# A change to a kernel

A Trainium2 kernel in Tile. Each change is traced through the code before it is run; then its result is given, and at the end why.

## The inputs

From the reference program:

~~~python
D_MODEL = 1024
BATCH = 1
SEQ = 512
DEPTH = 2
POOL_GROUPS = 4
POOL_WINDOWS = (2, 4, 8, 16)
POOL_WIDTH = 3 * D_MODEL // 8
POOL_GROUP_DIM = POOL_WIDTH // POOL_GROUPS
CONV_WIDTH = 3 * D_MODEL // 8
HEAD_DIM = 64
DIL_CONFIGS = ((128, 1), (512, 4), (2048, 16))
HEADS_PER_GROUP = 4
ATTN_HEADS = HEADS_PER_GROUP * len(DIL_CONFIGS)
ATTN_WIDTH = ATTN_HEADS * HEAD_DIM
ATTN_OUT_WIDTH = HEADS_PER_GROUP * HEAD_DIM
ROT_DIM = HEAD_DIM // 4
ROPE_THETA = 500000.0
QUERY_BLOCK = 128
N_BRANCHES = 3
IN_SPLITS = (POOL_WIDTH, CONV_WIDTH, CONV_WIDTH, CONV_WIDTH, ATTN_WIDTH, ATTN_WIDTH, ATTN_WIDTH, N_BRANCHES * D_MODEL)
IN_WIDTH = POOL_WIDTH + 3 * CONV_WIDTH + 3 * ATTN_WIDTH + N_BRANCHES * D_MODEL
MEM_LEN = 256
MEM_HEADS = 4
MEM_HEAD_DIM = D_MODEL // 8
MEM_WIDTH = MEM_HEADS * MEM_HEAD_DIM
D_FF = ((8 * D_MODEL // 3 + 127) // 128) * 128
CONV_K = 3
RMS_EPS = 1e-6
GRID_W = 64
CTX_LEN = 256
ROPE_THETA_2 = 10000.0
NORM_EPS = 1e-6
NEG_INF = -1e30
C_V = 64
def setup_inputs(seed=0):
    out = dict(first_inputs(seed))
    for name, value in second_inputs(seed + 1).items():
        if name != "x":
            out[name + "_2"] = value
    return out
def setup_inputs(seed=0):
    import zlib
    import numpy as np
    out = dict(_drawn_inputs(seed))
    spreads = {}
    factors = {'ada_b_2': 5.683,
     'norm_g_2': 3.206,
     'ab_sink_2': 64.0,
     'diff_lambda_2': 8.0,
     'diff_subln_g_2': 8.0,
     'mla_q_norm_g_2': 8.0,
     'mla_kv_norm_g_2': 7.593}
    for name, (base, spread) in spreads.items():
        noise = np.random.default_rng([zlib.crc32(name.encode()), seed]).standard_normal(out[name].shape)
        drawn = base * np.exp(spread * noise) if base else spread * noise
        out[name] = jnp.asarray(drawn.astype(out[name].dtype))
    for name, factor in factors.items():
        out[name] = (out[name] * factor).astype(out[name].dtype)
    return out
~~~

## The kernel

This version passes the check below. Parts that the changes do not touch are left out, as marked.

~~~python
import math
from contextlib import ExitStack
import numpy as np
import concourse.bass as bass
import concourse.tile as tile
from concourse import mybir
from concourse.masks import make_identity
from concourse._compat import with_exitstack
F32 = mybir.dt.float32
R = mybir.dt.float32r
BF = mybir.dt.bfloat16
I32 = mybir.dt.int32
# ... lines 13 to 16 left out
P = 128
S = 512
D = 1024
KC = D // P
DEPTH = 2
NF = 22
# ... lines 23 to 50 left out
    for _ in gen:
        pass
class Net:
    def __init__(self, tc, ctx, I, out):
        self.tc, self.nc, self.I, self.out = tc, tc.nc, I, out
# ... lines 56 to 58 left out
        self.ident = self.const.tile([P, P], F32, name="ident")
# ... lines 60 to 64 left out
    def pool(self, ctx, name, bufs=1, **kw):
        return ctx.enter_context(self.tc.tile_pool(name=name, bufs=bufs, reuse_waits="tile", **kw))
# ... lines 67 to 71 left out
        self.psum_pools(self.ringctx, ps=4)
    def psum(self, tag="ps"):
        pool, n = self.banks[tag]
        return pool.tile([P, 2, 512] if tag in ("ps", "S") else [P, 512], F32, name=tag, bufs=n)
    def copy(self, out, in_, scale=1.0):
        return self.nc.scalar.activation(out, in_, AF.Copy, scale=scale)
    def sub(self, out, a, b):
        return self.nc.vector.tensor_tensor(out, a, b, op=ALU.subtract)
    def split(self, hi, lo, src):
        self.copy(hi, src)
        self.sub(lo, src, f32(hi))
    def split_scaled(self, hi, lo, src, s):
        self.copy(hi, src, scale=s)
        self.nc.vector.scalar_tensor_tensor(lo, src, s, f32(hi), op0=ALU.mult, op1=ALU.subtract)
    def wload(self, src, pool=None):
        n = src.shape[1]
        pool = pool or self.wp
        raw = self.rawp.tile([P, 1024], F32, name="raw")
        hi = pool.tile([P, 1024], R, name="whi")
        lo = pool.tile([P, 1024], R, name="wlo")
        self.nc.sync.dma_start(raw[:, :n], src)
        self.split(hi[:, :n], lo[:, :n], raw[:, :n])
        return hi, lo
    def mm3(self, ps, l, r, first, last):
        mm = self.nc.tensor.matmul
        mm(ps, lhsT=l[0], rhs=r[0], start=first, stop=False)
        mm(ps, lhsT=l[0], rhs=r[1], start=False, stop=False)
        mm(ps, lhsT=l[1], rhs=r[0], start=False, stop=last)
# ... lines 100 to 120 left out
        ps = self.psum("ps" if "ps" in self.banks else "S")
        for kc in range(KC):
# ... lines 123 to 127 left out
    def prenorm(self, x, g, hT, t, shift=None, quick=False):
        h = self.big.tile([P, D], F32, name="big")
        r = self.rstd(x, junk=h.bitcast(BF))
        self.nc.vector.scalar_tensor_tensor(h, x, r, g, op0=ALU.mult, op1=ALU.mult)
        if shift is not None:
            (self.nc.vector if quick else self.nc.gpsimd).tensor_tensor(h, h, shift, op=ALU.add)
        self.to_T(h, hT, t)
    def postnorm(self, x, y, g, psum=False, last=False):
        stt = self.nc.vector.scalar_tensor_tensor
        r = self.rstd(y)
        yg = self.yg.tile([P, D], F32, name="yg")
        if psum and not last:
            stt(yg, y, r, g, op0=ALU.mult, op1=ALU.mult)
            self.nc.gpsimd.tensor_tensor(x, x, yg, op=ALU.add)
            return
        (self.nc.vector if last else self.nc.gpsimd).tensor_tensor(yg, y, g, op=ALU.mult)
        stt(x, yg, r, x, op0=ALU.mult, op1=ALU.add)
    def new_hT(self):
        return (self.hp.tile([P, KC, S], R, name="hThi"), self.hp.tile([P, KC, S], R, name="hTlo"))
    def new_hC(self):
        return (self.hcp.tile([P, KC, 256], R, name="hChi"), self.hcp.tile([P, KC, 256], R, name="hClo"))
    def lead1(self, name, l):
# ... lines 150 to 175 stand in the diff
            self.mm3(ps, (unit[0][:, c : c + w], unit[1][:, c : c + w]), (hT[0][:, kc, :n], hT[1][:, kc, :n]),
                     first and i == 0, last and i == len(kcs) - 1)
    def out_part(self, acts, wsrc, tiles, yps, first, last, epi):
        units = [self.wload(w) for w in wsrc]
# ... lines 180 to 188 left out
    def out_tiles(self, acts, units, tiles, epi):
        for t in tiles:
            ps = self.psum()
            for i, (a, u) in enumerate(zip(acts, units)):
                for hf in range(2):
                    c = slice(hf * 512, hf * 512 + 512)
                    self.mm3(ps[:, hf], self.at(a, t), (u[0][:, c], u[1][:, c]), i == 0, i == len(acts) - 1)
            epi(t, ps.rearrange("p a b -> p (a b)"))
# ... lines 197 to 202 left out
    def spill_x(self, write=True):
        d = self.xd.rearrange("(t p) d -> t p d", p=P)
        for t in range(4):
            if write:
                self.nc.sync.dma_start(d[t], self.x[t])
        self.xctx.close()
        return d if write else self.I["x"].rearrange("(j b) d -> b j d", b=4)
    def open_xc(self):
        self.xcctx = ExitStack()
        pool = self.pool(self.xcctx, "xc", side="right")
        self.xc = [pool.tile([P, D], F32, name=f"xc{t}") for t in range(2)]
# ... lines 214 to 216 left out
        nc, I = self.nc, self.I
# ... lines 218 to 251 left out
    def consts1(self):
        nc, I, c = self.nc, self.I, self.c1
        self.mask0 = c.tile([P, 7 * P], BF, name="mask0")
        self.mask12 = c.tile([P, 2 * P], BF, name="mask12")
        with self.tc.tile_pool(name="masktmp", bufs=1) as tp:
            m = tp.tile([P, 9 * P], F32, name="m")
            nc.sync.dma_start(m, I["mask1"])
            nc.vector.tensor_copy(self.mask0, m[:, : 7 * P])
            nc.vector.tensor_copy(self.mask12, m[:, 7 * P :])
        self.poolc = c.tile([P, 3, 2, 17], F32, name="poolc")
        nc.sync.dma_start(self.poolc, I["poolc"])
# ... lines 263 to 268 stand in the diff
            for kc in range(nk):
                w, k = ws[kc // 2], kc % 2
                self.mm3(ps, (hi[:, kc], lo[:, kc]),
                         (w[0][:, k * n : k * n + n], w[1][:, k * n : k * n + n]), kc == 0, kc == nk - 1)
                yield 1.27 * n
            evac(t, ps)
    def pipeline(self, items, fill, ns):
        for i in range(len(items) + 3):
            for d in (0, 2, 1, 3):
                if 0 <= i - d < len(items) and items[i - d][d] is not None:
                    items[i - d][d]()
            fill.run(ns)
    def ptile(self):
        self.turn = (self.turn + 1) % 3
        return self.yg.tile([P, D], F32, name="yg") if self.turn == 2 else self.big.tile([P, D], F32, name="big")
# ... lines 284 to 304 left out
        PT = self.ptp.tile([P, 6, P], F32, name="PT")[:, :nk]
# ... lines 306 to 318 left out
        nk = PTs[0].shape[1]
# ... lines 320 to 323 left out
        nc, W = self.nc, self.I["w_qkv"]
        tt = nc.vector.tensor_tensor
        for w, name in enumerate("qk"):
            tok = self.work.tile([P, 4, 384], F32, name="tok")
# ... lines 328 to 351 left out
    def items1(self, p, g, fill, oT):
        mm = self.nc.tensor.matmul
        sh = {}
        out = []
        def item(b, h):
# ... lines 357 to 373 left out
                st["P"], r = self.exps(st["s"], st["nm"], 768)
                self.norm_probs(st["P"], r)
            def tr():
                sh[b, h] = self.probs_T(st["P"], 6)
            def pv():
# ... lines 379 to 385 left out
                if b == 3:
                    self.copy(oT, sh["o"])
            return (qk, soft, tr, pv if h else None)
        return [item(b, h) for b in range(4) for h in range(2)]
    def shifts(self, dst, src, k):
        if k in (1, 2):
            return [(dst[:, k:4, :], src[:, 0 : 4 - k, :]), (dst[:, 0:k, 1:], src[:, 4 - k : 4, : P - 1])]
        j = k // 4
        return [(dst[:, :, j:], src[:, :, : P - j])]
    def conv3(self, c, u, w):
        nc = self.nc
        nc.scalar.activation(c, u, AF.Identity, scale=w[:, 2:3])
        for k in (1, 2):
            for d, s in self.shifts(c, u, k):
                nc.vector.scalar_tensor_tensor(d, s, w[:, 2 - k : 3 - k], d, op0=ALU.mult, op1=ALU.add)
    def conv_branch(self, l, hT, bT):
        nc, I = self.nc, self.I
        cw = self.work.tile([P, 3, 3], F32, name="cw")
        nc.sync.dma_start(cw, I["conv_b_w"][l])
        four = lambda ap: ap.rearrange("p (b j) -> p b j", b=4)
        for c in range(3):
            ts = []
            for i in range(3):
                ps = self.psum("p")
                yield from self.projT_steps(ps, self.wload(I["w_conv"][l, 3 * c + i]), hT)
                if i < 2:
                    t = self.t2.tile([P, 512], F32, name="t2")
                if i == 0:
                    self.copy(t, ps)
                    u = t
                elif i == 1:
                    nc.vector.tensor_tensor(u, u, ps, op=ALU.mult)
                    self.conv3(four(t), four(u), cw[:, c])
                    cv = t
                else:
                    nc.vector.tensor_tensor(bT[c], cv, ps, op=ALU.mult)
    def pool_in(self, l, hT, pooled):
        nc, I = self.nc, self.I
        for c in range(3):
            ps = self.psum("p")
            yield from self.projT_steps(ps, self.wload(I["w_pool"][l, c]), hT)
            new = lambda: self.t2.tile([P, 4, P], F32, name="t2")
            u = new()
            self.copy(u, ps.rearrange("p (b j) -> p b j", b=4))
            cur, keep = u, []
            for i, k in enumerate((1, 2, 4, 8)[: c + 2]):
                nxt = new()
                nc.gpsimd.tensor_copy(nxt, cur)
                for (d, s), (d0, _) in zip(self.shifts(nxt, cur, k), self.shifts(cur, cur, k)):
                    nc.gpsimd.tensor_tensor(d, d0, s, op=ALU.add)
                cur = nxt
                keep.append(nxt)
            t = new()
            pc = self.poolc[:, c]
            for i, s in enumerate(keep[-2:]):
                nc.vector.tensor_tensor(s[:, :, 0:4], s[:, :, 0:4], pc[:, i, 1:17].rearrange("p (b j) -> p b j", b=4), op=ALU.mult)
            nc.vector.scalar_tensor_tensor(t, keep[-2], pc[:, 0, 0:1], u, op0=ALU.mult, op1=ALU.subtract)
# ... lines 443 to 447 left out
        nc, I = self.nc, self.I
# ... lines 449 to 459 left out
    def projT_steps(self, ps, unit, hT):
        for kc in range(KC):
            c = slice(kc * P, (kc + 1) * P)
            self.mm3(ps, (unit[0][:, c], unit[1][:, c]), (hT[0][:, kc], hT[1][:, kc]), kc == 0, kc == KC - 1)
            yield 648
    def mix1(self, l, hT, lead):
        nc, I = self.nc, self.I
        with ExitStack() as ctx:
            cf = ExitStack()
            with ExitStack() as c2:
# ... lines 470 to 490 stand in the diff
                fill.add("pool", self.pool_out(l, pooled, aF))
                self.pipeline(self.items1(0, gs[0], fill, oF[0]) + self.items1(1, gs[1], fill, oF[1]), fill, 5800)
                fill.drain()
            self.open_ring()
            mp = self.pool(ctx, "mT", KC)
            with ExitStack() as c2:
# ... lines 497 to 502 left out
                aT, bT, oT = ([parts(f) for f in F] for F in (aF, bF, oF))
                cf.close()
                self.open_x(back)
                mT = []
                for d in range(KC):
# ... lines 508 to 512 left out
                        th = self.t2.tile([P, 512], F32, name="t2")
# ... lines 514 to 518 left out
                        n = self.t2.tile([P, 512], F32, name="t2")
# ... lines 520 to 523 left out
                    t = mp.tile([P, 2, 512], R, name="mT")
                    self.split_scaled(t[:, 0], t[:, 1], m, 0.5)
                    mT.append((t[:, 0], t[:, 1]))
            self.mem_tiles(l)
# ... lines 528 to 534 stand in the diff
        mp = self.pool(self.mctx, "mem", side="right")
        g = self.gain(self.I["norm_memkv"][l])
        self.mT = (mp.tile([P, KC, 256], R, name="mThi"), mp.tile([P, KC, 256], R, name="mTlo"))
        for t in range(2):
            m = self.yg.tile([P, D], F32, name="yg")
            self.nc.sync.dma_start(m, self.I["mem"][t * P : (t + 1) * P])
            self.prenorm(m, g, self.mT, t)
    def out_full(self, ctx, acts, W, tiles, epi):
        wo = self.pool(ctx, "wo", 3)
        Wo = W.rearrange("(k p) d -> k p d", p=P)
        self.out_tiles(acts, [self.wload(Wo[k], wo if k > 4 else None) for k in range(KC)], tiles, epi)
    def mem1(self, l, hT, lead):
        nc, I = self.nc, self.I
        with ExitStack() as ctx:
# ... lines 549 to 552 left out
            mT = self.mT
# ... lines 554 to 559 left out
            for u in range(4):
                w = self.wload(I["w_mv"][l, u])
                for k in range(2):
                    kc = 2 * u + k
                    for t in range(2):
# ... lines 565 to 570 stand in the diff
            pp = self.pool(ctx, "P", 2)
            units = [self.wload(I["w_mq"][l, h]) for h in range(4)]
            qT = [u4.tile([P, 2, 512], R, name="u4") for _ in range(4)]
            oT = [u4.tile([P, 2, 512], R, name="u4") for _ in range(4)]
            def queries(half):
                cs = slice(half * 256, half * 256 + 256)
# ... lines 577 to 581 left out
            def attend(half):
                Ps = []
                for t in (2 * half, 2 * half + 1):
                    q = slice(t * P, (t + 1) * P)
# ... lines 586 to 588 left out
                        self.mm3(sv[:, h], (qT[h][:, 0, q], qT[h][:, 1, q]), (kT[:, h, 0], kT[:, h, 1]), True, True)
                    Pt = pp.tile([P, 4, 256], F32, name="P")
                    self.softmax(Pt, sv, 4)
                    Ps.append(Pt)
                return Ps
            def values(half, Ps):
                cs = slice(half * 256, half * 256 + 256)
                PT = (mp.tile([P, 8, 256], R, name="PThi"), mp.tile([P, 8, 256], R, name="PTlo"))
                for i, Pt in enumerate(Ps):
                    pt = self.psum()
                    for k in range(8):
                        nc.tensor.transpose(pt[:, k // 4, (k % 4) * P : (k % 4 + 1) * P], Pt[:, k // 2, (k % 2) * P : (k % 2 + 1) * P], self.ident)
                    qh = slice(i * P, (i + 1) * P)
                    self.split(PT[0][:, :, qh], PT[1][:, :, qh], pt.rearrange("p a (k q) -> p (a k) q", q=P))
                for h in range(0, 4, 2):
                    ps = self.psum()
                    for i in range(2):
                        v = slice((h + i) * P, (h + i + 1) * P)
                        for k in range(2):
                            self.mm3(ps[:, i, :256], (V[0][:, k, v], V[1][:, k, v]), (PT[0][:, 2 * (h + i) + k], PT[1][:, 2 * (h + i) + k]), k == 0, k == 1)
                        self.split(oT[h + i][:, 0, cs], oT[h + i][:, 1, cs], ps[:, i, :256])
            queries(0)
            Ps = attend(0)
            queries(1)
            values(0, Ps)
            Ps = attend(1)
            g = self.gain(I["norm_mem_post"][l])
            hT, pre = lead()
# ... lines 617 to 623 stand in the diff
        return hT
    def softmax(self, Pt, sv, group, nsink=None):
        nc = self.nc
        nm = self.sm.tile([P, 4], F32, name="nm4")[:, :group]
        nc.vector.tensor_reduce(nm, sv, axis=AX.X, op=ALU.min)
        if nsink is not None:
# ... lines 630 to 633 left out
        if nsink is not None:
# ... lines 635 to 637 left out
            nc.vector.tensor_tensor(den, den, es, op=ALU.add)
# ... lines 639 to 649 stand in the diff
        with ExitStack() as ctx:
            cp = self.pool(ctx, "cw")
            self.t2 = self.pool(ctx, "t2", 5)
# ... lines 653 to 655 left out
            cw = cp.tile([P, NF, 3], F32, name="cw")
            nc.sync.dma_start(cw, I["conv_ffn_w"][l])
            g = self.gain(I["norm_ffn_post"][l])
            yps = {}
            Wd = I["w_down"][l].rearrange("(k p) d -> k p d", p=P)
            xs = self.x
            if last_layer:
                self.reorder()
            fill = Fill()
            fill.add("ada", self.ada_rows(l, ap))
            f0 = 0
            early = {}
            for n in (4, 4, 4, 3, 3, 4):
                acts = []
                for f in range(f0, f0 + n):
# ... lines 671 to 677 stand in the diff
                        ps = self.psum()
                        for i in range(2):
                            self.projT(ps[:, i], self.wload(I["w_up"][l, i * NF + f]), hT, range(KC), col=P)
                    c = self.t2.tile([P, 4, P], F32, name="t2")
                    self.conv3(c, ps[:, 0].rearrange("p (b j) -> p b j", b=4), cw[:, f])
                    cf = c.rearrange("p b j -> p (b j)")
                    nc.scalar.activation(cf, cf, AF.Silu)
                    a = self.t2.tile([P, 512], F32, name="t2")
# ... lines 686 to 692 left out
                    else:
                        self.split(t[:, 0], t[:, 1], a)
                    acts.append((t[:, 0], t[:, 1]))
                    if f > 1:
                        fill.run(3)
                epi = None
# ... lines 699 to 705 stand in the diff
    def reorder(self):
        nc = self.nc
        d = self.dram.tile([S, D], F32, name="xd")
        for b in range(4):
            nc.sync.dma_start(d[b * P : (b + 1) * P], self.x[b])
        for t in range(4):
            for b in range(4):
                nc.sync.dma_start(self.x[t][32 * b : 32 * b + 32], d[b * P + 32 * t : b * P + 32 * t + 32])
    def ada_setup(self):
        nc, I = self.nc, self.I
        raw = self.const.tile([P, KC, 2], F32, name="craw")
        nc.sync.dma_start(raw[:, :, 0], I["c_2"].rearrange("o (k p) -> p (o k)", p=P))
        nc.sync.dma_start(raw[:, :, 1], I["c_ctx_2"].rearrange("(k p) -> p k", p=P))
        self.cs = self.const.tile([P, KC, 2], F32, name="cs")
        nc.scalar.activation(self.cs, raw, AF.Silu)
        self.ones = self.const.tile([P, 32], F32, name="ones")
        nc.gpsimd.memset(self.ones, 1.0)
        self.ada = [self.dram.tile([2, 6, D], F32, name=f"ada{l}") for l in range(DEPTH)]
    def ada_rows(self, l, pool):
        nc, I = self.nc, self.I
        for i in range(6):
# ... lines 727 to 745 left out
            for q in range(4):
                r, h = q // 2, q % 2
                rows, cols = slice(32 * q, 32 * q + 32), slice(h * 512, h * 512 + 512)
# ... lines 749 to 751 left out
                nc.tensor.matmul(ps[rows], lhsT=self.ones, rhs=acc[r][:, cols], start=True, stop=True, tile_position=(0, 32 * q))
            nc.vector.tensor_tensor(bias, bias, ps, op=ALU.add)
            if gi is not None:
                nc.vector.scalar_tensor_tensor(bias, bias, 1.0 if i in (1, 4) else 0.0, ng, op0=ALU.add, op1=ALU.mult)
            for q in range(4):
# ... lines 757 to 768 stand in the diff
        with self.tc.tile_pool(name="masktmp", bufs=1) as tp:
# ... lines 770 to 808 left out
    def transposed(self, tok, col, tiles, dst, scale, w=P, tag="p"):
        tiles = list(tiles)
# ... lines 811 to 819 left out
    def proj_ab(self, hT, i, g, tags, tiles=(0, 1, 2, 3, 4, 5)):
        tok = self.work.tile([P, 6, 256], F32, name="tok")
        v = self.work.tile([P, 6, P], F32, name="v", bufs=3)
        def evac(t, ps):
            self.copy(tok[:, t], ps[:, 0:256])
            self.nc.vector.tensor_copy(v[:, t], ps[:, 256:384])
            if t < 4:
                for u, nh in ((tok, 4), (v, 2))[: 2 if i == 4 else 1]:
                    self.rope2(u[:, t].rearrange("p (h d) -> p h d", d=64), self.tabs["cos_ab"][:, t], self.tabs["sin_ab"][:, t], nh, 64)
# ... lines 829 to 831 left out
        for n, src, col, s in lst:
# ... lines 833 to 839 left out
        sh = {}
# ... lines 841 to 871 left out
            def tr():
                sh["T", t] = self.probs_T(sh[t][0][0], 6)
# ... lines 874 to 889 left out
            def tr():
                sh["T", t] = self.probs_T(sh[t][0][0], 2)
            return (qk, soft, tr, lambda: finish(t, 2))
        return [item(t, m, t == 0 and m == 0) for t in range(4) for m in range(2)] + [ctx_item(t) for t in (4, 5)]
    def window_items(self, g4, g5, fill, oT):
        nc = self.nc
        mm = nc.tensor.matmul
        sh = {}
# ... lines 898 to 924 left out
                st["P"], r = self.exps(st["s"], st["nm"], nk * P, sink)
                self.norm_probs(st["P"], r)
            def tr():
                sh[t, c, kv] = self.probs_T(st["P"], nk)
# ... lines 929 to 940 left out
        def ctx_item(t, half, kv):
# ... lines 942 to 952 left out
                st["P"] = self.ptile()[:, :512]
                i = 4 * kv + 2 * half
                self.softmax(st["P"].rearrange("p (c k) -> p c k", c=2), st["s"], 2, nsink=self.nsink[:, i : i + 2])
            def tr():
                sh[t, half, kv] = self.probs_T(st["P"], 4).rearrange("p (c k) q -> p k c q", k=2)
# ... lines 958 to 966 left out
            return (qk, soft, tr, pv if kv else None)
        return [item(t, c, kv) for t in range(4) for c in range(4) for kv in range(2)] + [ctx_item(t, half, kv) for t in (4, 5) for half in range(2) for kv in range(2)]
    def mix_ab(self, hT, lead):
        nc, I = self.nc, self.I
        with ExitStack() as ctx:
# ... lines 972 to 994 stand in the diff
                for h in range(4):
                    items += self.diff_items(h, gs[h], fill, oB[h])
                self.pipeline(items, fill, 2900)
                fill.drain()
                oT = self.new_hT() + self.new_hC()
                self.pipeline(self.window_items(gs[4], gs[5], fill, oT), fill, 0)
                for t in range(6):
                    ps = self.psum("p")
                    for h in range(4):
                        nc.tensor.transpose(ps[:, h * P : (h + 1) * P], oB[h][:, t], self.ident)
                    hi, lo = self.at(oT, t)
                    self.split(hi[:, 4:8], lo[:, 4:8], ps.rearrange("p (h q) -> p h q", h=4))
# ... lines 1007 to 1023 stand in the diff
        nt = len(xs)
        tiles = (4, 5, 0, 1, 2, 3)[6 - nt :]
        with ExitStack() as ctx:
# ... lines 1027 to 1029 left out
            gx = gc = None
            yps = {}
            Wd = I["ffn_w2_2"][l].rearrange("(k p) d -> k p d", p=P)
            W = I["ffn_w13_2"]
            f0 = 0
            early, earlyc = {}, {}
            hc = hT[2:]
            for n in parts:
                acts = []
                for f in range(f0, f0 + n):
                    if f == 0:
                        load = [[self.wload(W[l, i * NF + k]) for i in range(2)] for k in range(2)]
                        if nt > 4:
                            for k in range(2):
                                earlyc[k] = self.psum()[:, 0].rearrange("p (i n) -> p i n", i=2)
# ... lines 1045 to 1051 stand in the diff
                    else:
                        ps = self.psum()
                        pc = self.psum()[:, 0].rearrange("p (i n) -> p i n", i=2) if nt > 4 else None
                        for i in range(2):
                            u = self.wload(W[l, i * NF + f])
# ... lines 1057 to 1065 left out
                    a = ap.tile([P, 2, nt * P], R, name="a")
                    self.split(a[:, 0], a[:, 1], s)
                    acts.append((a[:, 0], a[:, 1]))
                epi = None
                if f0 + n == NF:
# ... lines 1071 to 1077 stand in the diff
    def mla_latents(self, hT, lat, kTs):
        nc, I = self.nc, self.I
# ... lines 1080 to 1082 left out
        gk = work.tile([P, 256], F32, name="gk")
        nc.sync.dma_start(gk, I["mla_kv_norm_g_2"].rearrange("e d -> (e d)").partition_broadcast(P))
        qlT = (lat.tile([P, 3, 512], R, name="qlhi"), lat.tile([P, 3, 512], R, name="qllo"))
        klT = (lat.tile([P, 2, 768], R, name="klhi"), lat.tile([P, 2, 768], R, name="kllo"))
        krs = work.tile([P, 6, 96], F32, name="krs")
        nc.gpsimd.memset(krs, 0.0)
        def norm_T(src, n, g, dst, t):
            r = self.rstd(src, n)
            tok = work.tile([P, 384], F32, name="lat", bufs=2)[:, :n]
            nc.vector.scalar_tensor_tensor(tok, src, r, g, op0=ALU.mult, op1=ALU.mult)
            ps = self.psum()[:, 0]
            for c in range(n // P):
                nc.tensor.transpose(ps[:, c * P : (c + 1) * P], tok[:, c * P : (c + 1) * P], self.ident)
            q = slice(t * P, (t + 1) * P)
            self.split(dst[0][:, :, q], dst[1][:, :, q], ps[:, :n].rearrange("p (c q) -> p c q", c=n // P))
        def kv_evac(t, ps):
            nc.vector.tensor_copy(krs[:, t, 64:96], ps[:, 256:288])
            if t < 4:
                self.rope2(krs[:, t : t + 1, 64:96], self.tabs["cos_c"][:, t], self.tabs["sin_c"][:, t], 1, 32)
            norm_T(ps[:, :256], 256, gk, klT, t)
        drain(self.tok_proj(hT, I["mla_w_kv_2"], (4, 5, 0, 1, 2, 3), 288, kv_evac, tags=("ps",)))
        drain(self.tok_proj(hT, I["mla_w_q_2"], range(4), 384, lambda t, ps: norm_T(ps, 384, gq, qlT, t), tags=("ps",)))
        ps = self.psum().rearrange("p a b -> p (a b)")
        for t in range(6):
            nc.tensor.transpose(ps[:96, t * P : (t + 1) * P], krs[:, t], self.ident)
        for j in range(2):
            self.split(kTs[j][0][64:96, 0], kTs[j][1][64:96, 0], ps[64:96, :768])
# ... lines 1110 to 1112 left out
    def proj_mla(self, grp, pr, qlT, klT, kT, g, tags):
        nc, I = self.nc, self.I
        if pr == 0:
            tok = g["tok"] = self.work.tile([P, 4, 384], F32, name="tok")
            def evac(t, ps):
                self.copy(tok[:, t], ps)
                self.rope2(tok[:, t].rearrange("p (h d) -> p h d", d=96)[:, :, 64:96], self.tabs["cos_c"][:, t], self.tabs["sin_c"][:, t], 4, 32)
# ... lines 1120 to 1145 left out
    def mla_items(self, grp, pr, kT, g, fill, after, oT):
        sh = {}
        def item(t, h):
# ... lines 1149 to 1163 left out
                st["P"], r = self.exps(st["s"], st["nm"], 768)
                self.norm_probs(st["P"], r)
            def tr():
                sh[t, h] = self.probs_T(st["P"], 6)
            def pv():
# ... lines 1169 to 1173 left out
                if t == 3:
                    self.split(oT[0][:, 2 * grp + pr], oT[1][:, 2 * grp + pr], sh["o"])
            return (qk, soft, tr, pv if h else None)
        return [item(t, h) for t in range(4) for h in range(2)]
    def mix_mla(self, hT, lead):
        nc, I = self.nc, self.I
# ... lines 1180 to 1192 stand in the diff
                    self.psum_pools(c3, S=2, T=2, o=1, p=1)
                    self.work = self.pool(c3, "attn")
                    self.ptp = self.pool(c3, "PT", 3)
                    fill = Fill()
                    gs = [{} for _ in range(4)]
                    keys = [(grp, pr) for grp in range(4) for pr in range(2)]
                    proj = [self.proj_mla(grp, pr, qlT, klT, kTs[pr], gs[grp], ("p",) if grp + pr else ("p", "T", "T")) for grp, pr in keys]
                    drain(proj[0])
                    after = list(zip(keys, proj))[1:] + [None]
                    items = []
                    for (grp, pr), nxt in zip(keys, after):
                        items += self.mla_items(grp, pr, kTs[pr], gs[grp], fill, nxt, oT)
                    self.pipeline(items, fill, 1100)
                    fill.drain()
            self.open_x(back)
            self.open_ring()
            return self.b2_out(ctx, 1, oT, I["mla_w_out_2"][0], self.x, lead)
    def run(self, ctx, stop=None):
# ... lines 1211 to 1213 left out
        self.gp = self.pool(ctx, "gain", 3)
        self.turn = 0
        self.big = self.pool(ctx, "big", 2)
        self.yg = self.pool(ctx, "yg", 1)
        self.jk = self.pool(ctx, "junk")
# ... lines 1219 to 1231 stand in the diff
                    "mem": lambda: self.lead1("norm_ffn_pre", l),
                    "ffn": lambda: self.lead1("norm_mix_pre", l + 1) if l + 1 < DEPTH else self.lead2(0, 0, c=False),
                }
# ... lines 1235 to 1254 stand in the diff
    def dump2(self):
        self.ringctx.close()
# ... lines 1257 to 1289 left out
    col = lambda l, i: w_in[l][:, edges[i] : edges[i + 1]]
    def qkv(l):
        ps = []
# ... lines 1293 to 1357 left out
    tok = 4 * np.arange(4)[None, :] + np.arange(4)[:, None]
# ... lines 1359 to 1368 left out
    I = {k: nc.dram_tensor(f"in_{k}_dram", a.shape, mybir.dt.from_np(a.dtype), kind="ExternalInput").ap() for k, a in arrays.items()}
# ... lines 1370 to 1380 left out
~~~

## The check

Each version is built for the chip and then run in the instruction-level simulator with its race detector on. The run must end, and the outputs must be finite and agree with the reference within bounds. A version can fail by a data race, a semaphore race, a deadlock, NaN or inf, wrong values, a read of memory that it has not written, or a refusal by the build. The simulator fills memory that was never written with NaN and refuses most reads of bytes that still belong to an earlier tile. Tile gives a tile its slot at its first write; tiles of one tag take their slots in the order in which the code first writes them, while other ready work may be reordered; a deadlock over slots is found when the kernel is built.

## Change 1, to the kernel above

~~~diff
--- before.py
+++ after.py
@@ -150,26 +150,27 @@
         g = self.gain(self.I[name][l])
         hT = self.new_hT()
         return hT, lambda t: self.prenorm(self.x[t], g, hT, t)
-    def lead2(self, l, i, c=True):
+    def lead2(self, l, i, c=True, gp=None):
         hT = self.new_hT() + (self.new_hC() if c else ())
         rows = {}
         def pre(t):
             row = int(t > 3)
             if row not in rows:
-                rows[row] = self.mod_row(l, row, i + 1), self.mod_row(l, row, i)
+                rows[row] = [self.mod_row(l, row, i + k, gp if row else None) for k in (1, 0)]
             g, shift = rows[row]
             self.prenorm(self.x[t] if t < 4 else self.xc[t - 4], g, hT, t, shift, quick=t == 3)
         return hT, pre
-    def ending(self, post, pre, tiles):
-        done = []
+    def ending(self, post, pre, lag=1):
         def epi(t, y):
-            if pre and done:
-                pre(done[-1])
+            if len(self.late) > lag:
+                self.late.pop(0)[1]()
             post(t, y)
-            done.append(t)
-            if pre and len(done) == len(tiles):
-                pre(t)
+            if pre:
+                self.late.append((t, lambda: pre(t)))
         return epi
+    def ready(self, t):
+        while any(u == t for u, _ in self.late):
+            self.late.pop(0)[1]()
     def projT(self, ps, unit, hT, kcs, col=0, n=S, w=P, off=0, first=True, last=True):
         for i, kc in enumerate(kcs):
             c = off + i * col
@@ -263,6 +264,7 @@
     def tok_proj(self, hT, wsrc, tiles, n, evac, nk=KC, tags=("p",)):
         ws = [self.wload(wsrc[u]) for u in range((nk + 1) // 2)]
         for i, t in enumerate(tiles):
+            self.ready(t)
             tag = tags[i % len(tags)]
             ps = (self.psum()[:, 0] if tag == "ps" else self.psum(tag))[:, :n]
             hi, lo = self.at(hT, t)
@@ -470,21 +472,24 @@
                 if l > 0:
                     self.ringctx.close()
                 self.psum_pools(c2, S=2, T=2, o=1, p=1)
-                if hT is None:
+                if l == 0:
                     hT, pre = self.lead1("norm_mix_pre", l)
                     for t in range(4):
                         pre(t)
-                back = self.spill_x(l > 0)
-                fp = self.pool(cf, "brf", 8, side="right")
+                    self.rope1()
+                    self.consts1()
+                    self.ada_setup()
                 self.t2 = self.pool(c2, "t2", 6)
                 self.work = self.pool(c2, "attn")
                 self.qk = self.pool(c2, "qk", 6)
                 self.ptp = self.pool(c2, "PT", 4)
-                oF, aF, bF = ([fp.tile([P, 512], F32, name="brf") for _ in range(n)] for n in (2, 3, 3))
                 fill = Fill()
                 gs = [{}, {}]
                 pooled = []
                 drain(self.proj1(l, 0, hT, gs[0], ("p", "T", "T")))
+                back = self.spill_x(l > 0)
+                fp = self.pool(cf, "brf", 8, side="right")
+                oF, aF, bF = ([fp.tile([P, 512], F32, name="brf") for _ in range(n)] for n in (2, 3, 3))
                 fill.add(1, self.proj1(l, 1, hT, gs[1], ("p",)))
                 fill.add("pool", self.pool_in(l, hT, pooled))
                 fill.add("conv", self.conv_branch(l, hT, bF))
@@ -528,7 +533,7 @@
             g = self.gain(I["norm_mix_post"][l])
             hT, pre = lead()
             post = lambda t, y: self.postnorm(self.x[t], y, g, psum=True, last=t == 3)
-            self.out_full(ctx, mT, I["w_out"][l], range(4), self.ending(post, pre, range(4)))
+            self.out_full(ctx, mT, I["w_out"][l], range(4), self.ending(post, pre))
         return hT
     def mem_tiles(self, l):
         self.mctx = ExitStack()
@@ -565,6 +570,7 @@
                         hi, lo = self.at(mT, t)
                         self.mm3(ps[:, t], (hi[:, kc], lo[:, kc]), (w[0][:, k * 512 : k * 512 + 512], w[1][:, k * 512 : k * 512 + 512]),
                                  kc == 0, kc == KC - 1)
+            self.ready(3)
             self.split(V[0], V[1], ps)
             self.mctx.close()
             mp = self.pool(ctx, "PT")
@@ -617,7 +623,7 @@
             Wo = I["w_mo"][l].rearrange("(k p) d -> k p d", p=P)
             units = [self.wload(Wo[k]) for k in range(4)]
             acts = [(o[:, 0], o[:, 1]) for o in oT]
-            epi = self.ending(lambda t, y: self.postnorm(self.x[t], y, g, psum=True, last=t == 3), pre, range(4))
+            epi = self.ending(lambda t, y: self.postnorm(self.x[t], y, g, psum=True, last=t == 3), pre)
             self.out_tiles(acts, units, (0, 1), epi)
             values(1, Ps)
             self.out_tiles(acts, units, (2, 3), epi)
@@ -639,11 +645,13 @@
         nc.vector.reciprocal(den, den)
         for h in range(group):
             self.norm_probs(Pt[:, h], den[:, h : h + 1])
-    def up_lead(self, nlead, load, pss, hT, cols, extra=None):
-        for cs in cols:
-            for f in range(nlead):
+    def up_lead(self, load, pss, hT):
+        for half in range(2):
+            cs = slice(half * 256, half * 256 + 256)
+            for f in range(2):
                 for i in range(2):
-                    self.projT(pss[f][:, i, cs], load[f][i], (hT[0][:, :, cs], hT[1][:, :, cs]), range(KC), col=P, n=cs.stop - cs.start)
+                    self.projT(pss[f][:, i, cs], load[f][i], (hT[0][:, :, cs], hT[1][:, :, cs]), range(KC), col=P, n=256)
+                self.ready(2 + f)
     def ffn1(self, l, hT, lead):
         nc, I = self.nc, self.I
         last_layer = l == DEPTH - 1
@@ -671,7 +679,7 @@
                     if f == 0:
                         load = [[self.wload(I["w_up"][l, i * NF + k]) for i in range(2)] for k in range(2)]
                         early = {k: self.psum() for k in range(2)}
-                        self.up_lead(2, load, early, hT, (slice(0, 256), slice(256, 512)))
+                        self.up_lead(load, early, hT)
                     if f in early:
                         ps = early[f]
                     else:
@@ -699,7 +707,7 @@
                 if f0 + n == NF:
                     fill.drain()
                     hT, pre = lead()
-                    epi = self.ending(lambda t, y: self.postnorm(xs[t], y, g, last=t == 3), pre, range(4))
+                    epi = self.ending(lambda t, y: self.postnorm(xs[t], y, g, last=t == 3), pre)
                 self.out_part(acts, [Wd[f] for f in range(f0, f0 + n)], range(4), yps, f0 == 0, f0 + n == NF, epi)
                 f0 += n
         return hT
@@ -757,12 +765,10 @@
                 r, h = q // 2, q % 2
                 nc.sync.dma_start(self.ada[l][r : r + 1, i, h * 512 : h * 512 + 512], bias[32 * q : 32 * q + 1])
             yield 1
-    def mod_row(self, l, row, i):
-        t = self.gp.tile([P, D], F32, name="g")
+    def mod_row(self, l, row, i, pool=None):
+        t = (pool or self.gp).tile([P, D], F32, name="g")
         self.nc.sync.dma_start(t, self.ada[l][row, i].partition_broadcast(P))
         return t
-    def mod_gain(self, l, row, i):
-        return self.mod_row(l, row, i + 1), self.mod_row(l, row, i)
     def consts2(self, c):
         nc, I = self.nc, self.I
         self.mask2 = c.tile([P, 2 * P], BF, name="mask2")
@@ -972,23 +978,27 @@
             with ExitStack() as c2:
                 self.ringctx.close()
                 self.psum_pools(c2, S=2, T=2, o=1, p=1)
-                back = self.spill_x()
                 self.open_xc()
                 hT = hT + self.new_hC()
-                g, sh = self.mod_row(0, 1, 1), self.mod_row(0, 1, 0)
-                for t in (4, 5):
-                    self.prenorm(self.xc[t - 4], g, hT, t, sh)
-                self.xcctx.close()
+                rows = []
+                def pre(t):
+                    if not rows:
+                        rows.extend((self.mod_row(0, 1, 1), self.mod_row(0, 1, 0)))
+                    self.prenorm(self.xc[t - 4], rows[0], hT, t, rows[1])
+                self.late += [(4, lambda: pre(4)), (5, lambda: pre(5))]
                 cp = self.pool(c2, "const2")
                 self.consts2(cp)
                 self.tables(cp, ("cos_ab", "sin_ab"), 64)
                 self.work = self.pool(c2, "attn")
                 self.qk = self.pool(c2, "qk", 5)
-                self.ptp = self.pool(c2, "PT", 4)
-                oB = [cp.tile([P, 6, P], F32, name=f"oB{h}") for h in range(4)]
                 fill = Fill()
                 gs = [{} for _ in range(6)]
                 drain(self.proj_ab(hT, 0, gs[0], ("p", "T", "T")))
+                self.xcctx.close()
+                back = self.spill_x()
+                self.ptp = self.pool(c2, "PT", 4)
+                oBp = self.pool(c2, "oB")
+                oB = [oBp.tile([P, 6, P], F32, name=f"oB{h}") for h in range(4)]
                 for i in range(1, 6):
                     fill.add(i, self.proj_ab(hT, i, gs[i], ("p",)))
                 items = []
@@ -1007,17 +1017,16 @@
             self.open_x(back)
             self.open_xc()
             self.open_ring()
-            self.gp, gp = self.pool(ctx, "gains", 6), self.gp
             hT = self.b2_out(ctx, 0, oT, I["ab_w_out_2"], self.x + self.xc, lead)
-            self.gp = gp
         return hT
     def b2_out(self, ctx, l, oT, W, xs, lead):
         tiles = (4, 5, 0, 1, 2, 3)[6 - len(xs) :]
-        gc = self.mod_row(l, 1, 2) if len(xs) > 4 else None
-        gx = self.mod_row(l, 0, 2)
-        hT, pre = lead()
+        gp = self.pool(ctx, "gains", 4 if len(xs) > 4 else 1)
+        gc = self.mod_row(l, 1, 2, gp) if len(xs) > 4 else None
+        gx = self.mod_row(l, 0, 2, gp)
+        hT, pre = lead(gp)
         post = lambda t, y: self.postnorm(xs[t], y, gx if t < 4 else gc, psum=True, last=t == 3)
-        self.out_full(ctx, [[o[:, k] for o in oT] for k in range(KC)], W, tiles, self.ending(post, pre, tiles))
+        self.out_full(ctx, [[o[:, k] for o in oT] for k in range(KC)], W, tiles, self.ending(post, pre, 2 if len(tiles) > 4 else 1))
         return hT
     def ffn2(self, l, hT, xs, parts, nact, lead):
         nc, I = self.nc, self.I
@@ -1045,7 +1054,7 @@
                                 for i in range(2):
                                     self.projT(earlyc[k][:, i], load[k][i], hc, range(KC), col=P, n=256)
                         early = {k: self.psum() for k in range(2)}
-                        self.up_lead(2, load, early, hT, (slice(0, 256), slice(256, 512)))
+                        self.up_lead(load, early, hT)
                     if f in early:
                         ps = early[f]
                         pc = earlyc.get(f)
@@ -1071,7 +1080,7 @@
                     gc = self.mod_row(l, 1, 5) if nt > 4 else None
                     gx = self.mod_row(l, 0, 5)
                     hT, pre = lead() if lead else (None, None)
-                    epi = self.ending(lambda t, y: self.postnorm(xs[t], y, gx if t < 4 else gc, last=t == 3), pre, tiles)
+                    epi = self.ending(lambda t, y: self.postnorm(xs[t], y, gx if t < 4 else gc, last=t == 3), pre, 2 if nt > 4 else 1)
                 self.out_part(acts, [Wd[f] for f in range(f0, f0 + n)], tiles, yps, f0 == 0, f0 + n == NF, epi)
                 f0 += n
         return hT
@@ -1180,13 +1189,13 @@
         with ExitStack() as ctx:
             with ExitStack() as c2:
                 self.xcctx.close()
-                back = self.spill_x()
                 lat = self.pool(c2, "lat")
                 self.tables(lat, ("cos_c", "sin_c"), 32)
                 kTs = [(lat.tile([P, 2, 768], R, name=f"kThi{i}"), lat.tile([P, 2, 768], R, name=f"kTlo{i}")) for i in range(2)]
                 with ExitStack() as c3:
                     self.work = self.pool(c3, "latw")
                     qlT, klT = self.mla_latents(hT, lat, kTs)
+                back = self.spill_x()
                 oT = self.new_hT()
                 self.ringctx.close()
                 with ExitStack() as c3:
@@ -1219,13 +1228,11 @@
         self.dram = ctx.enter_context(tc.tile_pool(name="dram", bufs=1, space=bass.MemoryType.DRAM))
         self.xd = self.dram.tile([S, D], F32, name="xd")
         self.open_x(self.I["x"].rearrange("(j b) d -> b j d", b=4))
-        self.ada_setup()
+        self.late = []
         self.hp = self.pool(ctx, "hT")
         hT = None
         with ExitStack() as c:
             self.c1 = self.pool(c, "const1")
-            self.rope1()
-            self.consts1()
             for l in range(DEPTH):
                 leads = {
                     "mix": lambda: self.lead1("norm_mem_pre", l),
@@ -1235,20 +1242,25 @@
                 for n, lead in leads.items():
                     hT = getattr(self, n + "1")(l, hT, lead)
                     if stop == f"{n}{l}":
+                        for _, pre in self.late:
+                            pre()
                         if n == "mix":
                             self.mctx.close()
                         return self.dump1() if (n, l) != ("ffn", 1) else self.dump2()
         self.hcp = self.pool(ctx, "hC")
-        hT = self.mix_ab(hT, lambda: self.lead2(0, 3))
+        hT = self.mix_ab(hT, lambda gp: self.lead2(0, 3, gp=gp))
         if stop == "b2mix0":
+            self.ready(3)
             self.xcctx.close()
             return self.dump2()
         hT = self.ffn2(0, hT, self.x + self.xc, (3, 3, 3, 3, 3, 3, 4), 4, lambda: self.lead2(1, 0))
         if stop == "b2ffn0":
+            self.ready(3)
             self.xcctx.close()
             return self.dump2()
-        hT = self.mix_mla(hT, lambda: self.lead2(1, 3, c=False))
+        hT = self.mix_mla(hT, lambda gp: self.lead2(1, 3, c=False))
         if stop == "b2mix1":
+            self.ready(3)
             return self.dump2()
         self.ffn2(1, hT, self.x, (4, 4, 4, 3, 3, 4), 6, None)
         self.dump2()
~~~

### Trace

1. The hunks in order.
   - `lead2` gains `gp`, so row 1 gains can come from another pool.
   - `ending` queues `pre` on `self.late` with a `lag`. `ready(t)` drains that queue through tile t.
   - `tok_proj` calls `ready(t)` per tile.
   - `mix1` moves constants, `spill_x` and `brf` after other pools.
   - `mem1` calls `ready(3)` before splitting V.
   - `up_lead` loops over two column halves and calls `ready(2 + f)` after each f.
   - `ffn1` and `ffn2` use it.
   - `mod_row` gets a pool.
   - `mix_ab` defers tiles 4 and 5 and moves `oB`, PT and the spill.
   - `b2_out` opens a "gains" pool and uses lag 2 for six tiles.
   - `ffn2` does the same with its own lag.
   - `mix_mla` moves its spill. `run` creates `self.late` and drains it at the stop points.

2. Closure binding: does `lambda: pre(t)` capture a changing t? In `ending` the t is the parameter of one `epi` call, so each call has its own. In `mix_ab` the literals 4 and 5 are written out. Both bind correctly.

3. `mix1` to `mem1`, four tiles, lag 1. epi(0) leaves [0] and epi(1) leaves [0,1]. epi(2) runs pre(0) and leaves [1,2]. epi(3) runs pre(1) and leaves [2,3]. In `mem1` the K and V work uses `mT`, and `self.ready(3)` pops 2 and 3 before `queries(0)`. The gain for these norms is the latest of three `gain` calls (memkv, mix_post, lead), and the next printed one, `norm_mem_post`, comes after `attend(1)`. The V accumulator holds one of four `ps` slots, leaving room for the transposes. This closes.

4. `mem1` to `ffn1`: again [2,3] remain. `up_lead` half 0 reads `hT[0][:, :, 0:256]`, which is tiles 0 and 1, and both are written. After f=0, `ready(2)` runs pre(2); after f=1, `ready(3)` runs pre(3). Half 1 reads columns 256 to 511, now written. `early` holds two `ps` slots and two are free for the transposes. This closes.

5. `ffn1` to `mix1` of layer 1: [2,3] remain, and `tok_proj` calls `self.ready(t)` before tile t is read. `spill_x` now comes after `drain(self.proj1(...))`, so `self.x[2]` and `self.x[3]` are still present for their norms. `brf`, 8 × 2 KiB, opens only after the 16 KiB of x tiles have closed on the same side. The body of `proj1` is partly left out; the visible `tok_proj` carries the guard.

6. `ffn1` to `mix_ab`: late is [2,3] plus [4,5]. `tiles=(0, 1, 2, 3, 4, 5)` is walked by the projection, so each `ready` precedes its read. `xcctx.close()` and `spill_x` follow the drain. Gains: the tiles 2 and 3 gain plus the two rows make three, which equals the `gain` pool's bufs.

7. `mix_ab` to `b2_out`: `xs` has six tiles, so `tiles` is (4,5,0,1,2,3) and lag is 2. By hand:
   - epi(4): late [4].
   - epi(5): late [4,5].
   - epi(0): length 2 is not above 2, so late is [4,5,0].
   - epi(1): pre(4) runs, leaving [5,0,1].
   - epi(2): pre(5) runs, leaving [0,1,2].
   - epi(3): pre(0) runs, leaving [1,2,3].

   Gains: gc, gx and two row 1 tiles fill the 4-slot pool exactly; row 0 uses `self.gp`. So three norms, not two, are outstanding when `ffn2` starts.

8. `ffn2` with six tiles: who writes tile 1 of the new hT before its first read? `earlyc` reads only `hc = hT[2:]`, written by pre(4) and pre(5). Next comes `self.up_lead(load, early, hT)`. Its first trip has `cs = slice(0, 256)`, f=0, and calls `projT` on `hT[0][:, :, cs]`. Columns 0 to 127 were written by pre(0). Columns 128 to 255 belong to pre(1), still in `self.late`. No printed call to `ready` stands between `b2_out` and here, and left-out lines are unchanged while `ready` is new. The first `ready(2)` comes after the f=0 matmuls of half 0 and only then pops 1 and 2.

9. Could Tile's dependency tracking order that write first? Dependencies follow traced order. The matmul is traced before the write, so the later pre(1) becomes a write after a read and waits for the matmul. `lead2` made a new hT through `self.new_hT()`, and its slot (one buffer, shared with `oT`) was given at pre(0)'s write. Columns 128 to 255 of all eight kc blocks, hi and lo, are therefore unwritten in this tile and still hold bytes of the previous one. The matmul reads them on every schedule.

10. PSUM slots at that place: earlyc[0], earlyc[1], early[0] and early[1] take all four `ps` slots (two banks each, eight banks). pre(1) inside `ready(2)` needs a fifth through `to_T`. Is that a build deadlock? A slot frees if the readers of earlyc[0] can go ahead; earlyc itself needs only hC. Those readers lie in left-out lines 1057 to 1065. If they depend only on `pc`, the scheduler may move them ahead and the cycle breaks; the printed lines do not settle it.

11. Remaining places. `ffn2` to `mix_mla`: late is [1,2,3], the KV projection order (4,5,0,1,2,3) calls `ready` per tile, and xc is no longer needed when closed. In that ending `self.gp` has three slots: gc, gx and g1 come first. The row 1 shift takes gc's slot after post(5), and the row 0 pair takes the row 1 slots after pre(5). gx remains for post(3). This closes. `b2_out` for layer 1 has four tiles and lag 1, leaving [2,3], which suits the halves as in step 4.

12. Weighing: the read in step 8 happens on every schedule and nothing writes those columns of the new tile first. The possible slot cycle of step 10 would show at build, but hinges on unseen lines and on reordering the builder allows. The forecast is a refused read of hT's tile 1 columns in `ffn2` of layer 0, with a slot deadlock as the main alternative.

Verdict before the run: it reads memory that it has not written, or goes out of bounds (chance of passing: 4 in 100).

### Result

The version read memory that it had not written, or went out of bounds.

~~~text
RuntimeError: Attempt to read data for sbuf tensor hThi_19421 (id: 2632) accessed memory that's potentially conflicting with
  - hThi_17995 (line 146, 
~~~

## Trying a fix

Step 8 found this: `hThi_19421` is the new tile and `hThi_17995` the earlier one; the message is cut after line 146. Pre(1) must precede half 0. The same queue slips in `ffn1`: layer 1's `reorder()` permutes `self.x` before pre(2) and pre(3) read it.

~~~diff
--- before.py
+++ after.py
@@ -650,7 +650,7 @@
             cs = slice(half * 256, half * 256 + 256)
             for f in range(2):
+                self.ready(1 + 2 * f)
                 for i in range(2):
                     self.projT(pss[f][:, i, cs], load[f][i], (hT[0][:, :, cs], hT[1][:, :, cs]), range(KC), col=P, n=256)
-                self.ready(2 + f)
     def ffn1(self, l, hT, lead):
         nc, I = self.nc, self.I
@@ -668,6 +668,4 @@
             Wd = I["w_down"][l].rearrange("(k p) d -> k p d", p=P)
             xs = self.x
-            if last_layer:
-                self.reorder()
             fill = Fill()
             fill.add("ada", self.ada_rows(l, ap))
@@ -681,4 +679,6 @@
                         early = {k: self.psum() for k in range(2)}
                         self.up_lead(load, early, hT)
+                        if last_layer:
+                            self.reorder()
                     if f in early:
                         ps = early[f]
~~~

Pre(1) now precedes f=0, and pre(2) and pre(3) precede f=1. With both `earlyc` tiles live, pre(1) borrows the third `ps` slot before `early[0]`; the other two borrow the fourth before `early[1]`, so no fifth is needed. `reorder()` follows all pending norms and still precedes the residual additions. The remaining risk is a later fault hidden by the stopped run, or a dependence in left-out lines; passing is likely. Chance of passing: 84 in 100.

The patched version passed the check.

The run confirms that the patched version passes the whole check; it was not run on a chip. The first hunk cures the refused read by tracing pre(1) ahead of the matmuls that need it. It also moves pre(3), whose columns half 0 does not read, ahead of f=1 of half 0. The `reorder()` hunk was not tested alone, so the wrong values that it is meant to prevent are not proven.

## Why change 1 failed

The rule that decides the case, that most reads of bytes still belonging to an earlier tile are refused, is the check's own. Before the change the last `epi` call of `ending` left no `pre` unrun, which protected these matmuls. A chip would be harmed as well (not run): the code makes them take stale data as tile 1's activations, giving wrong sums.

The trace in hindsight. Step 8 decided it, with the counts of step 7.

Step 1's "`ffn2` does the same" holds for the lag only: `ffn2` opens no "gains" pool.

Step 4 is false where it ends "This closes." The columns are written, but on the last layer `self.reorder()` precedes `up_lead`, so pre(2) and pre(3) normalise rows already permuted: a second fault, missed, likely wrong values (no run shows it alone). The patched version calls `reorder` after `up_lead`.

Step 10 is false: "take all four `ps` slots" and "needs a fifth". At `ready(2)` early[1] has had no first write, so three slots are held and pre(1) gets the fourth. In the failing version all four are held at `ready(3)` after f=1, yet its build finished, which settles that doubt. The patched version runs pre(3) before early[1]'s first write and does not meet the question.

Step 5's "on the same side" for x rested on the left-out `open_x`.

Step 6 is false in its count, "the tiles 2 and 3 gain plus the two rows make three". `lead2` makes a gain and a shift for row 0, so there are four tiles for three slots. Nothing hangs by this, because the row 1 pair is made only after pre(3), the last reader of the row 0 pair, has been traced.

To carry over. When per-tile work is deferred into a queue with a lag, recount what is still queued for each caller's tile count and check that each consumer runs the queued work for a slice's columns before it reads that slice. Check also that nothing overwrites the deferred work's inputs meanwhile, as `reorder` does here.
